# A change to a kernel

A Trainium2 kernel in raw Bass. Each change is traced through the code before it is run; then its result is given, and at the end why.

## The inputs

From the reference program:

~~~python
D_MODEL = 1024
BATCH = 1
SEQ = 1024
DEPTH = 1
DEC_BATCH = 8
DEC_SEQ = 1
PAST_LEN = 512
PAGE_SIZE = 128
BR_WIDTH = 512
N_BRANCH = 4
DN_HEADS = 4
DN_DK = 128
DN_DV = 128
DN_QKV = 2 * DN_HEADS * DN_DK + DN_HEADS * DN_DV
DN_CHUNK = 64
CONV_W = 4
LRU_WIDTH = 512
LRU_BLOCKS = 8
LRU_BW = LRU_WIDTH // LRU_BLOCKS
LRU_C = 8.0
FOX_HEADS = 4
FOX_HD = 128
Q_BLOCK = 128
FOX_F_BIAS = 3.0
MEM_TOKENS = 256
MEM_HEADS = 4
MEM_HD = 128
EPS = 1e-6
F32 = jnp.float32
IN_SIZES = (
    DN_QKV, DN_HEADS * DN_DV, DN_HEADS, DN_HEADS,
    LRU_WIDTH, LRU_WIDTH,
    FOX_HEADS * FOX_HD, FOX_HEADS * FOX_HD, FOX_HEADS * FOX_HD, FOX_HEADS, FOX_HEADS * FOX_HD,
    MEM_HEADS * MEM_HD, MEM_HEADS * MEM_HD,
    N_BRANCH * D_MODEL)
IN_OFFSETS = tuple(int(o) for o in np.cumsum(IN_SIZES)[:-1])
N_IN = int(sum(IN_SIZES))
FOX_F_OFF = int(sum(IN_SIZES[:9]))
kernel_name = 'hybrid_gdn_rglru_fox_mem_step'
~~~

The reference program's inputs, by name, type and shape:

~~~text
x_prompt: float32 [1, 1024, 1024]
x_sample: float32 [8, 1, 1024]
cache_fox_k: float32 [1, 40, 128, 4, 128]
cache_fox_v: float32 [1, 40, 128, 4, 128]
cache_fox_logf: float32 [1, 40, 128, 4]
cache_mem_k: float32 [1, 8, 256, 4, 128]
cache_mem_v: float32 [1, 8, 256, 4, 128]
state_dn: float32 [1, 8, 4, 128, 128]
state_dn_conv: float32 [1, 8, 3, 1536]
state_lru_h: float32 [1, 8, 512]
state_lru_conv: float32 [1, 8, 3, 512]
page_table: int32 [8, 4]
mem_prompt: float32 [1, 256, 1024]
norm_w: float32 [1, 1024]
w_in: float32 [1, 1024, 10252]
b_in: float32 [1, 10252]
dn_conv_w: float32 [1, 4, 1536]
dn_A_log: float32 [1, 4]
dn_dt_bias: float32 [1, 4]
dn_onorm_w: float32 [1, 128]
lru_conv_w: float32 [1, 4, 512]
lru_conv_b: float32 [1, 512]
lru_w_r: float32 [1, 8, 64, 64]
lru_b_r: float32 [1, 512]
lru_w_i: float32 [1, 8, 64, 64]
lru_b_i: float32 [1, 512]
lru_lambda: float32 [1, 512]
fox_qn_w: float32 [1, 128]
fox_kn_w: float32 [1, 128]
mem_norm_w: float32 [1, 1024]
w_mem_kv: float32 [1, 1024, 1024]
mem_qn_w: float32 [1, 128]
mem_kn_w: float32 [1, 128]
w_branch: float32 [1, 4, 512, 1024]
w_out: float32 [1, 1024, 1024]
~~~

## The kernel

This version passes the check below. Parts that the changes do not touch are left out, as marked.

~~~python
from contextlib import ExitStack
import concourse.bass as bass
from concourse import mybir
F32 = mybir.dt.float32
F32R = mybir.dt.float32r
I32 = mybir.dt.int32
I8 = mybir.dt.int8
ALU = mybir.AluOpType
ACT = mybir.ActivationFunctionType
AX = mybir.AxisListType
P = 128
D = 1024
KD = D // P
SEQ = 1024
NB = 8
TOK = SEQ + NB
G3 = TOK // 3
TT8 = SEQ // P
H = 4
# ... lines 20 to 23 left out
MEM = 256
# ... lines 25 to 46 left out
PROW = {}
# ... lines 48 to 54 left out
class Steps:
    def __init__(self, eng, sem, state):
        self.eng, self.sem, self.state = eng, sem, state
    def step(self, ins):
        ins.then_inc(self.sem, 1)
        self.state[0] += 1
    def wait(self):
        self.eng.wait_ge(self.sem, self.state[0])
    def do(self, ins):
        self.step(ins)
        self.wait()
def heads(ap):
    return ap.rearrange("p (h d) -> p h d", h=H)
# ... lines 68 to 72 left out
    for _ in range(3):
# ... lines 74 to 88 left out
class Kernel:
    def __init__(self, nc, ins, outs, ctx):
        self.nc, self.i, self.o, self.ctx = nc, ins, outs, ctx
        sb = lambda n, s, d=F32: ctx.enter_context(nc.sbuf_tensor(n, s, d))
        sem = lambda n: ctx.enter_context(nc.semaphore(n))
# ... lines 94 to 97 left out
        self.ident = sb("ident", [P, P])
# ... lines 99 to 106 left out
        self.ps = ctx.enter_context(nc.psum_tensor("ps", [P, 8, 512], F32))
        self.merged = sb("merged", [P, KD, TOK])
        self.OT_space = ExitStack()
        self.OT = self.OT_space.enter_context(nc.sbuf_tensor("branch_in", [P, H, TOK], F32))
# ... lines 111 to 122 left out
    def sem(self, name):
        s = self.nc.alloc_semaphore(name=name)
        self.stage.append(s)
        return s
# ... lines 127 to 132 left out
    def V(self, eng):
# ... lines 134 to 162 left out
    def split_lo(self, pool, upto):
        for t in range(self.at_lo, min(upto, len(self.tiles))):
            nk = self.tiles[t][1]
            pool.wait_ge(self.w_hi, t + 1)
            pool.tensor_tensor(self.wL[:, t % 2, 0:nk], self.raw[:, t % 2, 0:nk],
                               self.wH[:, t % 2, 0:nk].bitcast(F32), ALU.subtract).then_inc(self.w_lo, 1)
# ... lines 169 to 176 left out
        _, nk, _ = self.tiles[t]
# ... lines 178 to 191 left out
def setup(K):
    nc, i = K.nc, K.i
    with ExitStack() as c:
        sb = lambda n, s, d=F32: c.enter_context(nc.sbuf_tensor(n, s, d))
        X = sb("x_rows", [P, TT8 + 1, D])
        SQ = sb("x_square", [P, D])
        SS, RS, TM = sb("x_ss", [P, 9]), sb("x_rstd", [P, 9]), sb("x_tm", [P, 9])
# ... lines 199 to 224 left out
        with nc.Block(no_gpsimd_drain=True) as block:
            @block.sync
            def _(sp):
                for t in range(TT8):
                    sp.dma_start(X[:, t], i["x_prompt"][0, t * P:(t + 1) * P]).then_inc(x_in, 16)
                sp.dma_start(X[0:NB, TT8], i["x_sample"][:, 0]).then_inc(x_in, 16)
# ... lines 231 to 234 left out
            def _(pool):
                pool.memset(K.ident[:], 0.0).then_inc(made, 1)
# ... lines 237 to 242 left out
            def _(act):
# ... lines 244 to 248 left out
                for t in range(9):
                    n = P if t < TT8 else NB
                    act.activation(SQ[0:n], X[0:n, t], ACT.Square, accum_out=SS[0:n, t:t + 1]).then_inc(squared, 1)
# ... lines 252 to 256 left out
                act.activation(K.hbias[:], K.bias[:], ACT.Identity, scale=0.5).then_inc(tab, 1)
                act.activation(K.hpar[:], K.par[:], ACT.Identity, scale=0.5).then_inc(tab, 1)
# ... lines 259 to 262 left out
                for k in range(KD):
# ... lines 264 to 268 left out
                    act.activation(K.hH[:, k, SEQ:TOK], K.ps[:, q + 2, 0:NB], ACT.Identity, scale=w).then_inc(hi, 1)
            @block.vector
            def _(dve):
# ... lines 272 to 276 left out
                for t in range(9):
                    n = P if t < TT8 else NB
                    dve.tensor_scalar(X[0:n, t], X[0:n, t], RS[0:n, t:t + 1], None, ALU.mult).then_inc(scaled, 1)
                for k in range(KD):
# ... lines 281 to 286 left out
                    dve.scalar_tensor_tensor(K.hL[:, k, SEQ:TOK], K.ps[:, q + 2, 0:NB], w,
                                             K.hH[:, k, SEQ:TOK].bitcast(F32), ALU.mult,
                                             ALU.subtract).then_inc(lo, 1)
            @block.tensor
            def _(pe):
# ... lines 292 to 302 left out
                for k in range(KD):
# ... lines 304 to 309 left out
                    pe.transpose(K.ps[:, q + 2, 0:NB], X[0:NB, TT8, k * P:(k + 1) * P],
                                 K.ident[0:NB, 0:NB]).then_inc(xT, 1)
def small_columns(K):
# ... lines 313 to 315 left out
    with ExitStack() as c:
        sb = lambda n, s, d=F32: c.enter_context(nc.sbuf_tensor(n, s, d))
        W = sb("sw", [P, KD, M])
        WH, WL = sb("swH", [P, KD, M], F32R), sb("swL", [P, KD, M], F32R)
        col = sb("sw_cols", [M, 8])
        Z, T1, U, S, S2, SP = (sb(n, [M, TOK]) for n in ("sz", "st1", "su", "ss", "ss2", "ssp"))
# ... lines 322 to 327 left out
        K.rows_out = K.sem("rows_out")
        with nc.Block(no_gpsimd_drain=True) as block:
# ... lines 330 to 341 left out
            def _(sp):
# ... lines 343 to 360 left out
                sp.dma_start(K.d_lf, VT[0:NB, TT8, FF:FF + 4]).then_inc(K.rows_out, 16)
# ... lines 362 to 369 left out
            def _(act):
# ... lines 371 to 376 left out
                act.activation(Z[:].rearrange("p (a b) -> p a b", a=3), K.ps[0:M, 0:3, 0:G3], ACT.Identity,
                               scale=col[:, 3:4], bias=col[:, 4:5]).then_inc(z, 1)
# ... lines 379 to 382 left out
                act.activation(EX[:], SP[:, SEQ:TOK], ACT.Exp).then_inc(beta, 1)
# ... lines 384 to 389 left out
                act.activation(VT[0:NB, TT8], K.ps[0:NB, 4, 0:M], ACT.Identity).then_inc(out, 1)
            @block.vector
            def _(dve):
                v = K.V(dve)
                dve.wait_ge(split, 1)
                dve.tensor_tensor(WL[:], W[:], WH[:].bitcast(F32), ALU.subtract).then_inc(split, 1)
# ... lines 396 to 407 left out
            def _(pe):
# ... lines 409 to 421 left out
                pe.transpose(K.ps[0:NB, 4, 0:M], SP[:, SEQ:TOK], K.ident[0:M, 0:M]).then_inc(tr, 1)
def conv_tiles(K, t0, n, name, state0, par, silu, OUT, tag, prompt_out, sample_out):
# ... lines 424 to 426 left out
    with ExitStack() as c:
        sb = lambda n_, s, d=F32: c.enter_context(nc.sbuf_tensor(tag + n_, s, d))
# ... lines 429 to 436 left out
        with nc.Block(no_gpsimd_drain=True) as block:
# ... lines 438 to 469 left out
            def _(dve):
                v = K.V(dve)
                dve.wait_ge(padded, 1)
                for j in range(n + 1):
                    if j < n:
# ... lines 475 to 486 left out
                        for k in range(PAD):
                            v.wait()
                            v.step(dve.scalar_tensor_tensor(y, x[:, k:k + SEQ], tap(k, j), y, ALU.mult, ALU.add))
                            ins = dve.scalar_tensor_tensor(ys, st[:, k], tap(k, j), ys, ALU.mult, ALU.add)
                            if k == PAD - 1:
                                ins.then_inc(conv, 1)
# ... lines 493 to 510 left out
def gate_branch(K, t0, name, OT, tag):
    nc = K.nc
    with ExitStack() as c:
        sb = lambda n_, s, d=F32: c.enter_context(nc.sbuf_tensor(tag + n_, s, d))
        G, TH = sb("_gx", [P, 2, TOK]), sb("_gth", [P, 2, TOK])
        th, prod, hi = K.sem(tag + "_gth"), K.sem(tag + "_gprod"), K.sem(tag + "_ghi")
        with nc.Block(no_gpsimd_drain=True) as block:
# ... lines 518 to 524 left out
            def _(act):
                for j in range(5):
                    if j < 4:
# ... lines 528 to 533 left out
                        act.activation(G[:, j % 2].rearrange("p (a b) -> p a b", a=3), K.psum(t), ACT.Identity,
                                       scale=0.5, bias=K.hbias[:, b:b + 1]).then_inc(K.evac_act, 1)
                        act.wait_ge(*K.emptied(t))
                        act.activation(TH[:, j % 2], G[:, j % 2], ACT.Tanh).then_inc(th, 1)
                    if j >= 1:
                        act.wait_ge(prod, j)
                        act.activation(K.brH[:, j - 1], OT[:, j - 1], ACT.Identity).then_inc(hi, 1)
            @block.vector
            def _(dve):
                v = K.V(dve)
                for j in range(5):
                    if j < 4:
                        dve.wait_ge(th, j + 1)
                        v.do(dve.scalar_tensor_tensor(G[:, j % 2], TH[:, j % 2], 1.0, G[:, j % 2], ALU.add, ALU.mult))
                        dve.tensor_tensor(OT[:, j], G[:, j % 2], OT[:, j], ALU.mult).then_inc(prod, 1)
# ... lines 549 to 557 left out
def merge_branch(K, t0, n):
    nc = K.nc
    with ExitStack() as c:
        sb = lambda n_, s, d=F32: c.enter_context(nc.sbuf_tensor(f"m{n}" + n_, s, d))
        TH, TM = sb("_th", [P, 2, TOK]), sb("_tm", [P, 2, TOK])
        with nc.Block(no_gpsimd_drain=True) as block:
# ... lines 564 to 570 left out
            def _(act):
                for d in range(KD):
# ... lines 573 to 578 left out
                    act.activation(TH[:, d % 2].rearrange("p (a b) -> p a b", a=3), K.psum(t), ACT.Tanh,
                                   scale=0.5, bias=K.hbias[:, b:b + 1]).then_inc(K.evac_act, 1)
# ... lines 581 to 600 left out
def output(K, t0):
    nc, i = K.nc, K.i
    NE = D // P
    with ExitStack() as c:
        sb = lambda n_, s, d=F32: c.enter_context(nc.sbuf_tensor("o" + n_, s, d))
# ... lines 606 to 610 left out
        with nc.Block(no_gpsimd_drain=True) as block:
            @block.sync
            def _(sp):
# ... lines 614 to 625 left out
                sp.wait_ge(y, TT8 + 1)
                sp.dma_start(K.o["y_s"][:, 0], X[0:NB, TT8 % 2]).then_inc(y_out[TT8 % 2], 16)
# ... lines 628 to 631 left out
            def _(pool):
                for e in range(NE):
                    t = t0 + e
                    pool.wait_ge(K.w_hi, t + 1)
                    pool.tensor_tensor(WL[:, :, e * P:(e + 1) * P], K.raw[:, t % 2],
                                       WH[:, :, e * P:(e + 1) * P].bitcast(F32), ALU.subtract).then_inc(K.w_lo, 1)
            @block.scalar
            def _(act):
                for k in range(KD):
                    act.activation(K.hH[:, k], K.merged[:, k], ACT.Identity, scale=0.5).then_inc(hi, 1)
# ... lines 642 to 645 left out
            def _(dve):
                for k in range(KD):
                    dve.wait_ge(hi, k + 1)
                    dve.scalar_tensor_tensor(K.hL[:, k], K.merged[:, k], 0.5, K.hH[:, k].bitcast(F32), ALU.mult,
                                             ALU.subtract).then_inc(lo, 1)
# ... lines 651 to 693 left out
def delta_rule(K):
    nc = K.nc
    with ExitStack() as c:
        sb = lambda n_, s, d=F32: c.enter_context(nc.sbuf_tensor("d" + n_, s, d))
# ... lines 698 to 701 left out
        SS, RN, TM = sb("_ss", [P, 2 * H]), sb("_rn", [P, 2 * H]), sb("_tm", [P, 2 * H])
# ... lines 703 to 705 left out
        KN, QN, KT, QT, DT, W = hs("_kn"), hs("_qn"), hs("_kT"), hs("_qT"), hs("_dT"), hs("_w")
# ... lines 707 to 713 left out
        OS, OR, OM = sb("_os", [P, H]), sb("_or", [P, H]), sb("_om", [P, H])
        qkv = lambda r, h, cols: K.OT[:, h, cols] if r == 0 else K.merged[:, (r - 1) * H + h, cols]
        OT = K.OT
        made = K.sem("dn_masks")
        S = {n_: K.sem("dn_" + n_) for n_ in
             ("rows_in", "tok", "square", "scaled", "back", "backed", "gram", "nu", "diff", "decay", "w", "pool",
              "unit", "first", "firsted", "m1", "m1e", "dxy", "upd", "wT", "wTe", "u", "ue", "o", "osq", "on",
              "oT", "oTe", "ds", "state", "stg", "ge", "fin", "fine", "kd")}
# ... lines 722 to 725 left out
        with nc.Block(no_gpsimd_drain=True) as block:
# ... lines 727 to 739 left out
            def _(pool):
# ... lines 741 to 750 left out
                for ch in range(NCH):
# ... lines 752 to 761 left out
                    pool.tensor_tensor(W[:], W[:], DT[:], ALU.mult).then_inc(S["w"], 1)
# ... lines 763 to 770 left out
            def _(act):
                a = K.A(act)
                def pre(ch):
# ... lines 774 to 792 left out
                    act.activation(Y[q][:], mb(K.ident[:]), ACT.Identity).then_inc(S["first"], 1)
                for c0 in range(0, NCH, 2):
# ... lines 795 to 801 left out
                    for ch in (c0, c0 + 1):
                        act.wait_ge(S["wT"], ch + 1)
                        act.activation(NWT[:], B[0], ACT.Identity, scale=-1.0).then_inc(S["wTe"], 1)
# ... lines 805 to 809 left out
                        act.activation(OT[:, :, ch * CH:(ch + 1) * CH], B[4], ACT.Identity,
                                       scale=K.par[:, PROW["dn_onorm_w"]:PROW["dn_onorm_w"] + 1]).then_inc(S["oTe"], 1)
# ... lines 812 to 951 left out
def delta_decode(K):
    nc, i = K.nc, K.i
    S4 = [P, NB, H, P]
    with ExitStack() as c:
        sb = lambda n_, s, d=F32: c.enter_context(nc.sbuf_tensor("e" + n_, s, d))
        SD, KB, T = sb("_state", S4), sb("_row", S4), sb("_prod", S4)
        R = sb("_rows", [NB, 2, H, P])
        SS, RN, TM = sb("_ss", [NB, 2, H]), sb("_rn", [NB, 2, H]), sb("_tm", [NB, 2, H])
        SK, UU, O = sb("_sk", [P, NB, H]), sb("_u", [P, NB, H]), sb("_o", [P, NB, H])
        OR, OQ = sb("_or", [32, P]), sb("_oq", [32, P])
        OS, OR1, OM = sb("_os", [32, 1]), sb("_or1", [32, 1]), sb("_om", [32, 1])
        N = {x: K.sem("de_" + x) for x in ("s_in", "k_in", "q_in", "tr", "sq", "rows", "rows_out", "k_used",
                                           "new", "o", "oT", "osq", "on", "ob")}
        with nc.Block(no_gpsimd_drain=True) as block:
# ... lines 966 to 981 left out
            def _(pe):
# ... lines 983 to 988 left out
                pe.transpose(K.ps[0:32, 2, 0:P], O[:].rearrange("p b h -> p (b h)"), K.ident[:]).then_inc(N["oT"], 1)
                pe.wait_ge(N["on"], 1)
                pe.transpose(K.ps[:, 3, 0:32], OR[:], K.ident[0:32, 0:32]).then_inc(N["ob"], 1)
            @block.scalar
            def _(act):
# ... lines 994 to 996 left out
                act.activation(OQ[:], K.ps[0:32, 2, 0:P], ACT.Square, accum_out=OS[:]).then_inc(N["osq"], 1)
                act.wait_ge(N["ob"], 1)
                act.activation(K.OT[:, :, SEQ:TOK].rearrange("p h b -> p b h"),
                               K.ps[:, 3, 0:32].rearrange("p (b h) -> p b h", b=NB), ACT.Identity,
                               scale=K.par[:, PROW["dn_onorm_w"]:PROW["dn_onorm_w"] + 1])
            @block.vector
            def _(dve):
# ... lines 1004 to 1012 left out
                for r in range(2):
                    ins = dve.tensor_tensor(R[:, r], heads(K.ps[0:NB, r]),
                                            RN[:, r].unsqueeze(2).broadcast_to([NB, H, P]), ALU.mult)
                ins.then_inc(N["rows"], 1)
# ... lines 1017 to 1026 left out
                for b in range(NB):
                    for h in range(H):
                        v.step(dve.tensor_scalar(SD[:, b, h], SD[:, b, h], K.alpha[:, 0, h, b:b + 1], None, ALU.mult))
                        ins = dve.tensor_scalar(T[:, b, h], KB[:, b, h], UU[:, b, h:h + 1], None, ALU.mult)
                        if (b, h) != (NB - 1, H - 1):
                            v.step(ins)
                ins.then_inc(N["k_used"], 1)
# ... lines 1034 to 1043 left out
def lru(K):
    nc, i = K.nc, K.i
    with ExitStack() as c:
        sb = lambda n_, s, d=F32: c.enter_context(nc.sbuf_tensor("l" + n_, s, d))
# ... lines 1048 to 1051 left out
        N = {x: K.sem("lru_" + x) for x in ("zero", "w_in", "gates", "tr", "ti", "nla", "a", "th", "u", "root",
                                            "h", "hT", "hTe", "out", "lam", "lamu", "xg", "ps")}
        lam = K.par[:, PROW["lru_lambda"]:PROW["lru_lambda"] + H]
        with nc.Block(no_gpsimd_drain=True) as block:
# ... lines 1056 to 1085 left out
            def _(act):
                act.wait_ge(N["lam"], 1)
                act.activation(SM[:, 1], SM[:, 1], ACT.Exp).then_inc(N["lamu"], 1)
                for t in range(H):
# ... lines 1090 to 1097 left out
                    act.activation(A[:, t], A[:, t], ACT.Exp, scale=-1.0).then_inc(N["a"], 1)
# ... lines 1099 to 1104 left out
            def _(dve):
# ... lines 1106 to 1111 left out
                for t in range(H):
# ... lines 1113 to 1118 left out
                    dve.scalar_tensor_tensor(U[:, t], K.OT[:, t], 1.0, U[:, t], ALU.add, ALU.mult).then_inc(N["u"], 1)
# ... lines 1120 to 1127 left out
class RowTurns:
    BANK = 6
    def __init__(self, K, tag):
        self.K, self.tag = K, tag
        self.turned, self.moved = K.sem(tag + "_turned"), K.sem(tag + "_turn_moved")
# ... lines 1133 to 1135 left out
    def out(self, tile, src, dst, n):
        self.turns.append((tile, "out", src, dst, n, len(self.turns)))
        return len(self.turns)
# ... lines 1139 to 1142 left out
    def pe(self, pe, turn):
        K = self.K
        _, kind, src, dst, n, m = turn
# ... lines 1146 to 1154 left out
        last.then_inc(self.turned, 1)
    def act(self, act, turn):
        K = self.K
        _, kind, src, dst, n, m = turn
        act.wait_ge(self.turned, m + 1)
        if kind == "out":
            act.activation(dst, heads(K.ps[0:n, self.BANK]), ACT.Identity).then_inc(self.moved, 1)
# ... lines 1162 to 1164 left out
def project_tiles(K, t0, n, row, DST, tag, x=None, cols=TOK, turns=None, rows=None, stores=(), RQ=None,
# ... lines 1166 to 1170 left out
    with ExitStack() as c:
        sb = lambda n_, s, d=F32: c.enter_context(nc.sbuf_tensor(tag + n_, s, d))
# ... lines 1173 to 1176 left out
        if rows is not None:
            row_list, sizes, norm, after = rows
            nt = len(sizes)
            T = sb("_t", [P, H, P])
            SS, RN, TM = (sb(x_, [P, nt, H]) for x_ in ("_ss", "_rn", "_tm"))
        flat = lambda x_: x_[:].rearrange("p a h -> p (a h)")
        with nc.Block(no_gpsimd_drain=True) as block:
# ... lines 1184 to 1213 left out
            def _(pe):
                def norms(j):
                    pe.wait_ge(sq, j + 1)
                    for t in range(TT8):
                        q = j * TT8 + t
# ... lines 1219 to 1232 left out
            def _(dve):
                v = K.V(dve)
                if rows is not None:
                    v.step(dve.memset(SS[:], 1.0))
                    v.do(dve.memset(T[:], 1.0))
                    for j, m in enumerate(sizes):
# ... lines 1239 to 1243 left out
                    for j, m in enumerate(sizes):
# ... lines 1245 to 1248 left out
                if RQ is not None:
                    dve.wait_ge(sums, H)
                    v.do(dve.tensor_scalar(flat(QS), K.ps[:, 7, 0:H * TT8], 1.0 / P, EPS, ALU.mult, ALU.add))
                    rsqrt(v, flat(QS), flat(RQ), flat(QM))
                    v.do(dve.tensor_scalar(flat(RQ), flat(RQ), SCALE, None, ALU.mult))
def attend(K, KT, V, RQ, tag, fox):
# ... lines 1255 to 1260 stand in the diff
    R = NB * H
    KEYS = lambda b: 2 + 2 * b
    LOGF, MAX, EXP, TURN, VALUES, TAKE, NEW, LAST = 17, 18, 19, 20, (lambda b: 21 + b), 29, 30, 31
    keys_at = {KEYS(b): b for b in range(NB)}
    values_at = {VALUES(b): b for b in range(NB)}
# ... lines 1266 to 1279 stand in the diff
        SB = sb("_scores", [P, NP, NB, H])
        DLG = sb("_d_logits", [R, max(PW, H * P)])
        QR = DLG[0:NB, 0:H * P].rearrange("p (h d) -> p h d", h=H)
        DL = DLG[:, 0:PW]
        PC = sb("_p_cols", [P, NP, R])
        DM, DS = sb("_dm", [R, 1]), sb("_ds", [R, 1])
        OA = sb("_oa", [P, R])
        M = {x: K.sem(tag + "_d_" + x) for x in
             ("q", "qsq", "qr", "q_out", "qb0", "qb1", "k_in0", "k_in1", "used", "sc", "scT", "max", "exp", "p", "pT",
              "pTe", "v_in0", "v_in1", "o", "oa", "pg", "lf_in", "lfT", "lfs", "row_in", "newT", "newv")}
        if fox:
# ... lines 1291 to 1295 left out
        w_bc = K.qnw if fox else K.mqnw
        cache = ("cache_fox_k", "cache_fox_v") if fox else ("cache_mem_k", "cache_mem_v")
        per_load = 16 * (NP if fox else 1)
        BANK = K.ps[:, 7]
        with nc.Block(no_gpsimd_drain=True) as block:
            @block.sync
            def _(sp):
                def load_c(h):
                    if fox:
                        if h >= 2:
                            sp.wait_ge(N["rel"], TT8 * (h - 1))
                        sp.dma_start(C[:, h % 2], K.d_rows[1, h:h + 1].broadcast_to([P, SEQ])
                                     ).then_inc(N[f"c_in{h % 2}"], 16)
                def load(which, b):
                    src = i[cache[which]]
                    s = M[("k_in" if which == 0 else "v_in") + str(b % 2)]
                    if not fox:
# ... lines 1313 to 1327 left out
                if fox:
# ... lines 1329 to 1337 left out
                if fox:
# ... lines 1339 to 1357 left out
            def _(pool):
                if not fox:
                    return
                g = K.G(pool)
                g.do(pool.memset(MK[:], 0.0))
                pool.affine_select(out=MK[:], in_=MK[:], compare_op=ALU.is_ge, fill=NEG, base=0,
                                   pattern=[[-1, P]], channel_multiplier=1).then_inc(N["mask"], 1)
# ... lines 1365 to 1371 stand in the diff
            @block.tensor
# ... lines 1373 to 1403 stand in the diff
                        pe.wait_ge(M["lf_in"], 16 * R)
                        for g in range(NP):
                            last = pe.transpose(BANK[0:R, g * P:(g + 1) * P], LF[:, g].rearrange("p b h -> p (b h)"),
                                                K.ident[:])
                        last.then_inc(M["lfT"], 1)
                    if n == MAX:
                        pe.wait_ge(M["sc"], NB)
                        if fox:
                            pe.wait_ge(M["lfs"], 1)
                        for g in range(NP):
                            last = pe.transpose(BANK[0:R, g * P:(g + 1) * P], SB[:, g].rearrange("p b h -> p (b h)"),
                                                K.ident[:])
                        last.then_inc(M["scT"], 1)
                    if n == TURN:
                        pe.wait_ge(M["p"], 1)
                        for g in range(NP):
                            last = pe.transpose(BANK[:, g * R:(g + 1) * R], DL[:, g * P:(g + 1) * P],
                                                K.ident[0:R, 0:R])
                        last.then_inc(M["pT"], 1)
                    if n in values_at:
                        b = values_at[n]
                        pe.wait_ge(M["pTe"], 1)
# ... lines 1426 to 1432 left out
                    if n == NEW and fox:
                        pe.wait_ge(M["newv"], 1)
                        pe.wait_ge(M["oa"], 1)
                        pe.matmul(BANK[:, 0:R], V3[:], K.ident[0:R, 0:R], start=True, stop=True
                                  ).then_inc(M["newT"], 1)
                for h in range(H):
                    last = pe.transpose(BANK[0:NB, h * P:(h + 1) * P], K.OT[:, h, SEQ:TOK], K.ident[:])
                last.then_inc(M["q"], 1)
                scores(0)
# ... lines 1442 to 1452 stand in the diff
                if fox:
                    dve.wait_ge(N["mask"], 1)
# ... lines 1455 to 1488 stand in the diff
                    v.do(dve.tensor_scalar(QS[:], QS[:], 1.0 / P, EPS, ALU.mult, ALU.add))
                    rsqrt(v, QS[:], QN[:], QM[:])
                    v.do(dve.tensor_scalar(QN[:], QN[:], SCALE, None, ALU.mult))
                    v.do(dve.tensor_tensor(QR, heads(BANK[0:NB]), QN[:].unsqueeze(2).broadcast_to([NB, H, P]),
                                           ALU.mult))
# ... lines 1494 to 1504 left out
                def decode_sum_logf():
# ... lines 1506 to 1513 left out
                    v.do(dve.tensor_scalar(CC, CC, LN[:, 0:1], None, ALU.subtract))
                def decode_max():
                    dve.wait_ge(M["scT"], 1)
                    if fox:
                        v.do(dve.tensor_tensor(DL, BANK[0:R, 0:PW], CC, ALU.subtract))
# ... lines 1519 to 1527 left out
                def decode_normalise():
                    dve.wait_ge(M["exp"], 1)
                    if fox:
                        v.do(dve.tensor_tensor(DS[:], DS[:], SN[:, 1:2], ALU.add))
                    v.do(dve.reciprocal(DS[:], DS[:]))
                    dve.tensor_scalar(DL, DL, DS[:, 0:1], None, ALU.mult).then_inc(M["p"], 1)
                    if fox:
                        v.do(dve.tensor_tensor(SN[:, 2:3], SN[:, 1:2], DS[:], ALU.mult))
                        dve.tensor_scalar(V3[:], V3[:], SN[:, 2:3], None, ALU.mult).then_inc(M["newv"], 1)
                def decode_add_new():
                    dve.wait_ge(M["newT"], 1)
                    dve.wait_ge(M["oa"], 1)
                    v.do(dve.tensor_tensor(K.OT[:, :, SEQ:TOK].rearrange("p h b -> p b h"),
                                           OA[:].rearrange("p (b h) -> p b h", b=NB),
                                           BANK[:, 0:R].rearrange("p (b h) -> p b h", b=NB), ALU.add))
                logits(0)
# ... lines 1544 to 1550 stand in the diff
                        decode_keys(keys_at[n])
                    if n == LOGF and fox:
                        decode_sum_logf()
                    if n == MAX:
                        decode_max()
                    if n == EXP:
                        decode_normalise()
                    if n == LAST and fox:
                        decode_add_new()
            @block.scalar
            def _(act):
                a = K.A(act)
                def exps(n):
# ... lines 1564 to 1585 stand in the diff
                        last = act.activation(DL, DL, ACT.Exp, bias=DM[:], accum_out=DS[:])
                        if fox:
                            a.step(last)
                            last = act.activation(SN[:, 1:2], SN[:, 0:1], ACT.Exp, bias=DM[:])
                        last.then_inc(M["exp"], 1)
                    if n == TURN:
                        act.wait_ge(M["pT"], 1)
                        act.activation(PC[:].rearrange("p g r -> p (g r)"), BANK[:, 0:NP * R], ACT.Identity
                                       ).then_inc(M["pTe"], 1)
                    if n == TAKE:
                        act.wait_ge(M["o"], NB)
                        dst = K.OT[:, :, SEQ:TOK].rearrange("p h b -> p b h")
                        act.activation(OA[:].rearrange("p (b h) -> p b h", b=NB) if fox else dst,
                                       BANK[:, 0:R].rearrange("p (b h) -> p b h", b=NB), ACT.Identity
                                       ).then_inc(M["oa"], 1)
                act.wait_ge(M["q"], 1)
                act.activation(QR, heads(BANK[0:NB]), ACT.Square).then_inc(M["qsq"], 1)
                exps(0)
# ... lines 1604 to 1613 stand in the diff
    with ExitStack() as c:
        sb = lambda n_, s, d=F32: c.enter_context(nc.sbuf_tensor("y" + n_, s, d))
        X = sb("_x", [P, 2, D])
        SQ = sb("_sq", [P, D])
        SS, RS, TM = sb("_ss", [P, 2]), sb("_rs", [P, 2]), sb("_tm", [P, 2])
        x_in, sq, sc = K.sem("mem_in"), K.sem("mem_sq"), K.sem("mem_scaled")
        tr, hi, lo = K.sem("mem_tr"), K.sem("mem_hi"), K.sem("mem_lo")
        with nc.Block(no_gpsimd_drain=True) as block:
# ... lines 1622 to 1626 left out
            def _(act):
                act.wait_ge(x_in, 32)
                for t in range(2):
                    act.activation(SQ[:], X[:, t], ACT.Square, accum_out=SS[:, t:t + 1]).then_inc(sq, 1)
                    act.wait_ge(sq, t + 1)
                for k in range(KD):
                    act.wait_ge(tr, k + 1)
                    w = K.par[:, PROW["mem_norm_w"] + k:PROW["mem_norm_w"] + k + 1]
                    act.activation(MH[:, k], K.ps[:, k % 4, 0:MEM], ACT.Identity, scale=w).then_inc(hi, 1)
            @block.vector
            def _(dve):
                v = K.V(dve)
                dve.wait_ge(sq, 2)
                v.do(dve.tensor_scalar(SS[:], SS[:], 1.0 / D, EPS, ALU.mult, ALU.add))
                rsqrt(v, SS[:], RS[:], TM[:])
                for t in range(2):
                    dve.tensor_scalar(X[:, t], X[:, t], RS[:, t:t + 1], None, ALU.mult).then_inc(sc, 1)
                for k in range(KD):
                    dve.wait_ge(hi, k + 1)
                    w = K.par[:, PROW["mem_norm_w"] + k:PROW["mem_norm_w"] + k + 1]
                    dve.scalar_tensor_tensor(ML[:, k], K.ps[:, k % 4, 0:MEM], w, MH[:, k].bitcast(F32), ALU.mult,
                                             ALU.subtract).then_inc(lo, 1)
            @block.tensor
            def _(pe):
                pe.wait_ge(sc, 2)
                for k in range(KD):
                    if k >= 4:
                        pe.wait_ge(lo, k - 3)
                    for t in range(2):
                        last = pe.transpose(K.ps[:, k % 4, t * P:(t + 1) * P], X[:, t, k * P:(k + 1) * P], K.ident[:])
                    last.then_inc(tr, 1)
def build(nc, ins, outs):
    with ExitStack() as ctx:
        K = Kernel(nc, ins, outs, ctx)
        dram = lambda name, shape: nc.dram_tensor(name, shape, F32).ap()
        K.d_rows = dram("rows_g_c_beta", (3, H, SEQ))
        K.d_ab = dram("decode_alpha_beta_rows", (2, H, NB))
        K.d_lf = dram("decode_logf", (NB, H))
        K.d_qk = dram("decode_qk", (2, NB, H, P))
        K.d_q = dram("decode_q", (NB, H, P))
# ... lines 1667 to 1670 left out
        def plan_merge(n):
            at[f"merge{n}"] = len(K.tiles)
            wb = ins["w_branch"][0, n]
            for d in range(KD):
                a = OFF["gate"] + n * D + d * P
                K.plan(ins["w_in"][0, :, a:a + P].rearrange("(k p) c -> p k c", p=P), KD, "act")
# ... lines 1677 to 1689 left out
        for e in range(8):
            K.plan(ins["w_mem_kv"][0, :, e * P:(e + 1) * P].rearrange("(k p) c -> p k c", p=P), KD, "act")
# ... lines 1692 to 1695 left out
        for e in range(KD):
            K.plan(ins["w_out"][0, :, e * P:(e + 1) * P].rearrange("(k p) c -> p k c", p=P), KD, "act")
        def branch_end(t_gate, name, n, tag):
            with ExitStack() as c:
                K.brH = c.enter_context(nc.sbuf_tensor(tag + "_brH", [P, H, TOK], F32R))
                K.brL = c.enter_context(nc.sbuf_tensor(tag + "_brL", [P, H, TOK], F32R))
                gate_branch(K, t_gate, name, K.OT, tag)
# ... lines 1703 to 1706 left out
        conv_tiles(K, at["dn_qkv"], 12, "dn_conv_w", 0, K.hpar, True,
                   lambda j: K.OT[:, j] if j < H else K.merged[:, j - H], "ca", "dn_conv", "dn_conv_s")
# ... lines 1709 to 1711 left out
        conv_tiles(K, at["lru_x"], 4, "lru_conv_w", 12, K.par, False, lambda j: K.OT[:, j], "cb", "lru_conv",
                   "lru_conv_s")
        lru(K)
        branch_end(at["lru_g"], "lru_g", 1, "gb")
        sizes = [P] * TT8 + [NB]
        cols = lambda j: slice(j * P, j * P + sizes[j])
        rows_of = lambda p, s: [outs[p][0, 0, t * P:(t + 1) * P] for t in range(TT8)] + [outs[s][0, :, 0]]
# ... lines 1719 to 1727 stand in the diff
                        "p (t h d) -> p t h d", t=TT8, h=H)
                    k_rows = [KR[:, j] for j in range(TT8)] + [KS[:]]
                    turns = RowTurns(K, "fkr")
                    after = [turns.out(j // 5, KX[:, :, cols(j)], k_rows[j], n) for j, n in enumerate(sizes)]
                    w = K.par[:, PROW["fox_qn_w"]:PROW["fox_qn_w"] + 1]
                    for j, n in enumerate(sizes):
                        turns.back(2 + j // 5, k_rows[j], KX[:, :, cols(j)], n, w, j + 1)
                    project_tiles(K, at["fv"], 4, BROW["fv"], VX, "fv", turns=turns,
                                  rows=(k_rows, sizes, K.knw, after),
                                  stores=[((turns.normed, j + 1), d, k_rows[j])
                                          for j, d in enumerate(rows_of("fox_k", "fox_k_s"))])
                v_rows = [VR[:, j] for j in range(TT8)] + [VS[:]]
                turns = RowTurns(K, "fvr")
                after = [turns.out(j // 3, VX[:, :, cols(j)], v_rows[j], n) for j, n in enumerate(sizes)]
                project_tiles(K, at["fq"], 4, BROW["fq"], K.OT, "fq", turns=turns, RQ=RQ, preload=False,
                              stores=[((turns.moved, after[j]), d, v_rows[j])
                                      for j, d in enumerate(rows_of("fox_v", "fox_v_s"))])
            attend(K, KX, VR, RQ, "fa", True)
        branch_end(at["fg"], "fg", 2, "gc")
        with ExitStack() as c:
            sb = lambda n_, s, d=F32: c.enter_context(nc.sbuf_tensor(n_, s, d))
            KX, VX = sb("mem_kT", [P, H, MEM]), sb("mem_vT", [P, H, MEM])
            KR, VR = sb("mem_k_rows", [P, 2, H, P]), sb("mem_v_rows", [P, 2, H, P])
            RQ = sb("mem_rq", [P, H, TT8])
            with ExitStack() as c2:
                MH = c2.enter_context(nc.sbuf_tensor("memH", [P, KD, MEM], F32R))
                ML = c2.enter_context(nc.sbuf_tensor("memL", [P, KD, MEM], F32R))
                memory_norm(K, MH, ML)
                t = at["mem_kv"]
                project_tiles(K, t, 4, None, KX, "mk", x=(MH, ML), cols=MEM)
                project_tiles(K, t + 4, 4, None, VX, "mv", x=(MH, ML), cols=MEM)
# ... lines 1759 to 1761 left out
            v_after = [turns.out(1, VX[:, :, cols(j)], VR[:, j], P) for j in range(2)]
# ... lines 1763 to 1766 left out
            project_tiles(K, at["mq"], 4, BROW["mq"], K.OT, "mq", turns=turns, RQ=RQ, preload=False,
                          rows=([KR[:, j] for j in range(2)], [P, P], K.mknw, after),
                          stores=[((turns.normed, j + 1), tile("mem_k", j), KR[:, j]) for j in range(2)] +
                                 [((turns.moved, v_after[j]), tile("mem_v", j), VR[:, j]) for j in range(2)])
            attend(K, KX, VR, RQ, "ma", False)
# ... lines 1772 to 1786 left out
def kernel(**inputs):
# ... lines 1788 to 1791 left out
    arrays, ins, outs = {}, {}, {}
    for name in INS:
        a = np.ascontiguousarray(inputs[name])
        arrays["in_" + name] = a
        ins[name] = nc.dram_tensor("in_" + name, a.shape, mybir.dt.from_np(a.dtype), kind="ExternalInput").ap()
    for name, shape in OUTS:
        outs[name] = nc.dram_tensor("out_" + name, shape, F32, kind="ExternalOutput").ap()
# ... lines 1799 to 1801 left out
~~~

## The check

Each version is built for the chip and then run in the instruction-level simulator with its race detector on. The run must end, and the outputs must be finite and agree with the reference within bounds. A version can fail by a data race, a semaphore race, a deadlock, NaN or inf, wrong values, a read of memory that it has not written, or a refusal by the build. The simulator fills memory that was never written with NaN and refuses most reads of bytes that still belong to an earlier tile.

## Change 1, to the kernel above

~~~diff
--- before.py
+++ after.py
@@ -1255,6 +1255,11 @@
     nc, i = K.nc, K.i
     its = [(h, t) for h in range(H) for t in range(TT8)]
     nb = [t + 1 if fox else MEM // P for _, t in its]
+    UB = 4 if fox else MEM // P
+    units = [(n, b, min(UB, nb[n] - b)) for n in range(len(its)) for b in range(0, nb[n], UB)]
+    of_tile = [[u for u, x in enumerate(units) if x[0] == n] for n in range(len(its))]
+    halves = [(n, a, min(512, nb[n] * P - a)) for n in range(len(its)) for a in range(0, nb[n] * P, 512)]
+    half_of = [[x for x in range(len(halves)) if halves[x][0] == n] for n in range(len(its))]
     W = SEQ if fox else MEM
     NP = PAGES if fox else MEM // P
     PW = NP * P
@@ -1266,14 +1271,15 @@
     with ExitStack() as c:
         sb = lambda n_, s, d=F32: c.enter_context(nc.sbuf_tensor(tag + n_, s, d))
         LG = sb("_logits", [P, 2, W])
-        PT = sb("_pT", [P, W // P, P])
-        NM, RS = sb("_negmax", [P, 2]), sb("_sum", [P, 2])
+        PT = sb("_pT", [P, 2, UB, P])
+        OQ = sb("_o_rows", [P, 2, P])
+        NM, RS = sb("_negmax", [P, 2]), sb("_sum", [P, 4])
         if fox:
             C = K.borrowed(tag + "_c_bc", 2, [P, 2, SEQ])
             CR = sb("_c_rel", [P, 2, SEQ])
             MK = sb("_mask", [P, P])
-        N = {x: K.sem(tag + "_" + x) for x in ("c_in0", "c_in1", "rel", "mask", "s", "lg", "max", "exp", "p", "pT", "pTe",
-                                               "o", "oe")}
+        N = {x: K.sem(tag + "_" + x) for x in ("c_in0", "c_in1", "rel", "mask", "s", "lg", "max", "exp", "rs", "pT",
+                                               "pTe", "v", "od", "b", "oe")}
         KV = [K.borrowed(f"{tag}_kv{q}", q, [P, NP, H, P])[:] for q in range(2)]
         QB = sb("_qb", [P, 2, H * P])
         QS, QN, QM = sb("_qs", [NB, H]), sb("_qn", [NB, H]), sb("_qm", [NB, H])
@@ -1365,7 +1371,7 @@
                 for n, (h, t) in enumerate(its):
                     pool.wait_ge(N[f"c_in{h % 2}"], 16 * (h // 2 + 1))
                     if n >= 2:
-                        pool.wait_ge(N["lg"], n - 1)
+                        pool.wait_ge(N["lg"], half_of[n - 2][-1] + 1)
                     w = nb[n] * P
                     pool.tensor_scalar(CR[:, n % 2, 0:w], C[:, h % 2, 0:w], K.TK[:, t, 1, h:h + 1], None, ALU.subtract
                                        ).then_inc(N["rel"], 1)
@@ -1373,31 +1379,37 @@
             def _(pe):
                 def scores(n):
                     h, t = its[n]
-                    if n >= 2:
-                        pe.wait_ge(N["lg"], n - 1)
-                    w = nb[n] * P
-                    for a in range(0, w, 512):
-                        last = pe.matmul(K.ps[:, 2 * (n % 2) + a // 512, 0:min(512, w - a)],
-                                         K.OT[:, h, t * P:(t + 1) * P], KT[:, h, a:min(a + 512, w)],
-                                         start=True, stop=True)
-                    last.then_inc(N["s"], 1)
-                def turn(n):
-                    pe.wait_ge(N["p"], n + 1)
-                    if n >= 1:
-                        pe.wait_ge(N["pTe"], n)
-                    for b in range(nb[n]):
-                        last = pe.transpose(K.ps[:, 4 + b // 4, (b % 4) * P:(b % 4 + 1) * P],
-                                            LG[:, n % 2, b * P:(b + 1) * P], K.ident[:])
+                    for x in half_of[n]:
+                        _, a, w = halves[x]
+                        if x >= 3:
+                            pe.wait_ge(N["lg"], x - 2)
+                        pe.matmul(K.ps[:, x % 3, 0:w], K.OT[:, h, t * P:(t + 1) * P], KT[:, h, a:a + w],
+                                  start=True, stop=True).then_inc(N["s"], 1)
+                def turn(u):
+                    n, b0, k = units[u]
+                    pe.wait_ge(N["exp"], n + 1)
+                    if u >= 2:
+                        pe.wait_ge(N["pTe"], u - 1)
+                    for b in range(k):
+                        last = pe.transpose(K.ps[:, 4 + u % 2, b * P:(b + 1) * P],
+                                            LG[:, n % 2, (b0 + b) * P:(b0 + b + 1) * P], K.ident[:])
                     last.then_inc(N["pT"], 1)
-                def values(n):
+                def values(u):
+                    n, b0, k = units[u]
                     h, t = its[n]
-                    pe.wait_ge(N["pTe"], n + 1)
+                    pe.wait_ge(N["pTe"], u + 1)
+                    if n >= 1 and b0 == 0:
+                        pe.wait_ge(N["od"], n)
+                    for b in range(k):
+                        last = pe.matmul(K.ps[:, 6, 0:P], PT[:, u % 2, b], V[:, b0 + b, h],
+                                         start=(b0 + b == 0), stop=(b0 + b == nb[n] - 1))
+                    last.then_inc(N["v"], 1)
+                def turn_back(n):
+                    pe.wait_ge(N["od"], n + 1)
                     if n >= 1:
                         pe.wait_ge(N["oe"], n)
-                    for b in range(nb[n]):
-                        last = pe.matmul(K.ps[:, 6, 0:P], V[:, b, h], PT[:, b], start=(b == 0),
-                                         stop=(b == nb[n] - 1))
-                    last.then_inc(N["o"], 1)
+                    pe.transpose(K.ps[:, 3, 0:P], OQ[:, n % 2], K.ident[:]
+                                 ).then_inc(N["b"], 1)
                 def decode(n):
                     if n == LOGF and fox:
                         pe.wait_ge(M["qr"], 1)
@@ -1442,11 +1454,16 @@
                 for n in range(len(its)):
                     if n + 1 < len(its):
                         scores(n + 1)
-                    if n >= 1:
-                        values(n - 1)
-                    turn(n)
+                    for u in of_tile[n]:
+                        turn(u)
+                        if u >= 1:
+                            values(u - 1)
+                    if n >= 2:
+                        turn_back(n - 2)
                     decode(n)
-                values(len(its) - 1)
+                values(len(units) - 1)
+                turn_back(len(its) - 2)
+                turn_back(len(its) - 1)
             @block.vector
             def _(dve):
                 v = K.V(dve)
@@ -1455,34 +1472,28 @@
                 def logits(n):
                     h, t = its[n]
                     w = nb[n] * P
-                    dve.wait_ge(N["s"], n + 1)
                     if n >= 2:
-                        dve.wait_ge(N["pT"], n - 1)
-                    q = 2 * (n % 2)
+                        dve.wait_ge(N["pT"], of_tile[n - 2][-1] + 1)
                     lg = LG[:, n % 2, 0:w]
                     rq = RQ[:, h, t:t + 1]
                     if fox:
                         dve.wait_ge(N["rel"], n + 1)
-                        m = min(w, 512)
-                        ins = dve.scalar_tensor_tensor(lg[:, 0:m], K.ps[:, q, 0:m], rq, CR[:, n % 2, 0:m], ALU.mult,
-                                                       ALU.subtract)
-                        if w > 512:
-                            v.step(ins)
-                            ins = dve.scalar_tensor_tensor(lg[:, 512:w], K.ps[:, q + 1, 0:w - 512], rq,
-                                                           CR[:, n % 2, 512:w], ALU.mult, ALU.subtract)
+                    for x in half_of[n]:
+                        _, a, m = halves[x]
+                        dve.wait_ge(N["s"], x + 1)
+                        if fox:
+                            ins = dve.scalar_tensor_tensor(lg[:, a:a + m], K.ps[:, x % 3, 0:m], rq,
+                                                           CR[:, n % 2, a:a + m], ALU.mult, ALU.subtract)
+                        else:
+                            ins = dve.tensor_scalar(lg[:, a:a + m], K.ps[:, x % 3, 0:m], rq, None, ALU.mult)
                         ins.then_inc(N["lg"], 1)
-                        dve.wait_ge(N["lg"], n + 1)
+                    dve.wait_ge(N["lg"], half_of[n][-1] + 1)
+                    if fox:
                         v.do(dve.tensor_tensor(lg[:, w - P:w], lg[:, w - P:w], MK[:], ALU.add))
-                    else:
-                        dve.tensor_scalar(lg, K.ps[:, q, 0:w], rq, None, ALU.mult).then_inc(N["lg"], 1)
-                        dve.wait_ge(N["lg"], n + 1)
                     dve.tensor_reduce(NM[:, n % 2:n % 2 + 1], lg, AX.X, ALU.max, negate=True).then_inc(N["max"], 1)
-                def normalise(n):
-                    w = nb[n] * P
+                def invert_sum(n):
                     dve.wait_ge(N["exp"], n + 1)
-                    v.do(dve.reciprocal(RS[:, n % 2:n % 2 + 1], RS[:, n % 2:n % 2 + 1]))
-                    dve.tensor_scalar(LG[:, n % 2, 0:w], LG[:, n % 2, 0:w], RS[:, n % 2:n % 2 + 1], None, ALU.mult
-                                      ).then_inc(N["p"], 1)
+                    dve.reciprocal(RS[:, n % 4:n % 4 + 1], RS[:, n % 4:n % 4 + 1]).then_inc(N["rs"], 1)
                 def decode_queries():
                     dve.wait_ge(M["qsq"], 1)
                     v.do(dve.tensor_reduce(QS[:], QR, AX.X, ALU.add))
@@ -1544,7 +1555,7 @@
                 for n in range(len(its)):
                     if n + 1 < len(its):
                         logits(n + 1)
-                    normalise(n)
+                    invert_sum(n)
                     if n == 0:
                         decode_queries()
                     if n in keys_at:
@@ -1564,22 +1575,25 @@
                     w = nb[n] * P
                     act.wait_ge(N["max"], n + 1)
                     act.activation(LG[:, n % 2, 0:w], LG[:, n % 2, 0:w], ACT.Exp, bias=NM[:, n % 2:n % 2 + 1],
-                                   accum_out=RS[:, n % 2:n % 2 + 1]).then_inc(N["exp"], 1)
-                def turned(n):
-                    act.wait_ge(N["pT"], n + 1)
-                    if n >= 1:
-                        act.wait_ge(N["o"], n)
-                    w = nb[n]
-                    k = min(w, 4)
-                    ins = act.activation(PT[:, 0:k], heads(K.ps[:, 4])[:, 0:k], ACT.Identity)
-                    if w > 4:
-                        ins = act.activation(PT[:, 4:w], heads(K.ps[:, 5])[:, 0:w - 4], ACT.Identity)
-                    ins.then_inc(N["pTe"], 1)
+                                   accum_out=RS[:, n % 4:n % 4 + 1]).then_inc(N["exp"], 1)
+                def turned(u):
+                    k = units[u][2]
+                    act.wait_ge(N["pT"], u + 1)
+                    if u >= 2:
+                        act.wait_ge(N["v"], u - 1)
+                    act.activation(PT[:, u % 2, 0:k], heads(K.ps[:, 4 + u % 2])[:, 0:k], ACT.Identity
+                                   ).then_inc(N["pTe"], 1)
+                def divide(n):
+                    act.wait_ge(N["v"], of_tile[n][-1] + 1)
+                    act.wait_ge(N["rs"], n + 1)
+                    if n >= 2:
+                        act.wait_ge(N["b"], n - 1)
+                    act.activation(OQ[:, n % 2], K.ps[:, 6, 0:P], ACT.Identity,
+                                   scale=RS[:, n % 4:n % 4 + 1]).then_inc(N["od"], 1)
                 def out(n):
                     h, t = its[n]
-                    act.wait_ge(N["o"], n + 1)
-                    act.activation(K.OT[:, h, t * P:(t + 1) * P], K.ps[:, 6, 0:P], ACT.Identity
-                                   ).then_inc(N["oe"], 1)
+                    act.wait_ge(N["b"], n + 1)
+                    act.activation(K.OT[:, h, t * P:(t + 1) * P], K.ps[:, 3, 0:P], ACT.Identity).then_inc(N["oe"], 1)
                 def decode(n):
                     if n == EXP:
                         act.wait_ge(M["max"], 1)
@@ -1604,10 +1618,15 @@
                 for n in range(len(its)):
                     if n + 1 < len(its):
                         exps(n + 1)
-                    turned(n)
-                    if n >= 1:
-                        out(n - 1)
+                    for u in of_tile[n]:
+                        turned(u)
+                        if n >= 1 and u == of_tile[n][0]:
+                            divide(n - 1)
+                    if n >= 2:
+                        out(n - 2)
                     decode(n)
+                divide(len(its) - 1)
+                out(len(its) - 2)
                 out(len(its) - 1)
 def memory_norm(K, MH, ML):
     nc, i = K.nc, K.i
@@ -1719,9 +1738,10 @@
         with ExitStack() as c:
             sb = lambda n_, s: c.enter_context(nc.sbuf_tensor(n_, s, F32))
             KX = sb("fox_kT", [P, H, TOK])
-            VR, VS = sb("fox_v_rows", [P, TT8, H, P]), sb("fox_v_new_rows", [NB, H, P])
+            VR = sb("fox_v_rows", [P, TT8, H, P])
             RQ = sb("fox_rq", [P, H, TT8])
-            with nc.sbuf_tensor("fox_vT", [P, H, TOK], F32) as VX:
+            with nc.sbuf_tensor("fox_vT", [P, H, TOK], F32) as VX, \
+                    nc.sbuf_tensor("fox_v_new_rows", [NB, H, P], F32) as VS:
                 with nc.sbuf_tensor("fox_k_new_rows", [NB, H, P], F32) as KS:
                     project_tiles(K, at["fk"], 4, BROW["fk"], KX, "fk")
                     KR = K.OT[:].rearrange("p h t -> p (h t)")[:, 0:SEQ * H].rearrange(
~~~

### Trace

1. Hunks in order.
   - Tables `units`, `of_tile`, `halves`, `half_of`; `UB` is 4 (fox) or 2.
   - `PT` becomes `[P, 2, UB, P]`; `OQ` is new; `RS` has four columns; semaphores `p`, `o` give way to `rs`, `v`, `od`, `b`.
   - Pool's wait on `lg` is recounted.
   - PE: scores in banks 0-2, turns in 4/5 per unit, values accumulate in bank 6 as [query, d], `turn_back` in bank 3.
   - PE loop and tail.
   - DVE: `logits` per half, `invert_sum` replaces `normalise`.
   - DVE loop.
   - ACT: `turned(u)`, `divide`, `out` from bank 3.
   - ACT loop and tail.
   - `VS` moves into the `fox_vT` scope.

2. Tables. For fox, t=0..3 gives one half and one unit; t=4..7 gives two of each. Per head that is 12, so 48 halves and 48 units. Tile 4 has units 4 (b0=0, k=4) and 5 (b0=4, k=1), and halves 4 (512 wide) and 5 (128). Mem has 32 of each, with w=256, k=2. All widths are at most one bank, and unit and half indices run consecutively from 0.

3. Algebra and operands. `pe.matmul(K.ps[:, 6, 0:P], PT[:, u % 2, b], V[:, b0 + b, h], ...)` has a stationary operand [keys, queries] and a moving operand [keys, d], so bank 6 holds [query, d]. `RS` is one sum per query partition, so `scale=RS[:, n % 4:n % 4 + 1]` divides the right rows. Turning `OQ` gives [d, query], the layout of `K.OT[:, h, ...]`. The DVE instruction has one PSUM tensor and `CR` in SBUF, which is legal; ACT reads PSUM and writes SBUF.

4. Scores banks. Half x waits `lg >= x-2`, meaning halves 0..x-3 are read; the previous user of bank x%3 is half x-3. x=5 waits 3, so half 2 has left bank 2. x=47 waits 45, so half 44 is gone. Bank 3 is no longer used for scores. Each half increments `s`, and DVE waits `s >= x+1` before its read. Ordered.

5. `LG`, `NM` and `CR`. `logits(n)` overwrites slot n%2 after `pT` reaches the last unit of n-2 plus one. Those transposes waited `exp >= n-1`, so `exps(n-2)` has read `NM` and finished with `LG`. With `normalise` removed, does anything still read `LG` after the turns? No. The mask add and reduction wait `lg >= half_of[n][-1] + 1`, covering both halves. Pool overwrites `CR` after the last half of n-2; for n=6 that is half 5, `lg >= 6`.

6. Turn buffers. `turn(u)` waits `pTe >= u-1`, which is `turned(u-2)`, the previous reader of bank 4+u%2. `turned(u)` waits `v >= u-1`, which is `values(u-2)`, the previous reader of `PT[:, u % 2]`. At u=5: `pTe >= 4`, `v >= 4`. Both close.

7. Bank 6. The group starts at block 0 and stops at nb-1, across two units when t>=4. Could a transpose between the units clear its bits? The Trainium skill's PSUM page limits a first matmul's clearing to its own bank and quadrants; the intervening transposes go to banks 3-5. `divide(n - 1)` waits for the tile's last `v`, and the next first unit, that of tile n, waits `od >= n`. No read overlaps a write.

8. `OQ` and bank 3. `divide(n)` waits `b >= n-1`, so `turn_back(n-2)` has read that `OQ` slot. `turn_back(n)` waits `od >= n+1` and `oe >= n`, so the slot is filled and bank 3 was emptied by `out(n-1)`.

9. `RS`. `exps(n)` writes column n%4; the earlier user is `divide(n-4)`. PE runs `turn_back(n-4)`, which waits `od >= n-3`, in iteration n-2, before `scores(n)` in n-1; `s`, `logits(n)` and `max` carry that order to `exps(n)`. The reciprocal waits `exp`, and `divide` waits `rs`. A two-slot `RS` would have been the doubt; four slots and this chain dispose of it.

10. Circular waits, start. PE issues scores 0 and 1, then `turn(0)` needs `exp>=1`, supplied by `exps(0)`. Iteration 1: `turn(1)`, then `values(0)` with `pTe>=1`. ACT iteration 1: `turned(1)`, then `divide(0)` with `v>=1`, `rs>=1`. Iteration 2: `turn(2)`, then `values(1)` with `od>=1`, then `turn_back(0)`. ACT does `out(0)` after `divide(1)`. No cycle.

11. Middle, tile 4. PE: `turn(4)`, `values(3)`, `turn(5)`, `values(4)`, which needs `od>=4`. ACT: `turned(4)`, then `divide(3)` needs `v>=4`, already issued as `values(3)`, `rs>=4` from DVE iteration 3 and `b>=2` from PE iteration 3. It then reaches `turned(5)`, which needs `v>=4`. `scores(5)` needs at most `lg>=5`, i.e. half 4 of tile 4, produced in DVE iteration 3. Progress holds.

12. Tail. Iteration 31 does `turn_back(29)`, `divide(30)`, `out(29)`. Then `values(last)`, `divide(31)` (`b>=30`, met), `turn_back(30)` (`od>=31`, `oe>=30`), `out(30)`, `turn_back(31)` (`oe>=31`), `out(31)`. Mem has `od>=31` before its last values, given by `divide(30)`.

13. Decode steps. `decode_max` at 18 waits for PE's end of iteration 18; that needs `divide(17)` and `rs>=18`, from DVE iteration 17. `decode_normalise` at 19 waits for ACT's end of 19, needing `rs>=19`, from iteration 18. `decode_add_new` at 31 waits on PE's 30. Bank 7 is touched by none of the new code, and its own printed `M` waits stand.

14. Space. Fox: `PT` stays at 4096 bytes, `OQ` adds 1024, `RS` 8 before padding, and `VS` gives back 2048 during attend. Mem: `PT` grows 1024 and `OQ` 1024, with the fox-only tensors absent. Small growth; the total cannot be formed.

15. `VS` lifetime. Its last printed uses are `v_rows` and the `fox_v_s` store in the `fq` projection, inside the scope; `attend` does not receive it. Does the store's DMA finish before the bytes are reused? The waits ending `project_tiles` are left out. `KS` is stored by the `fv` projection and freed directly after it, and that projection's `K.OT`-resident `KR` is rewritten by `fq`, which points to stores awaited within the call.

16. Stale names. Printed code no longer uses `N["p"]` or `N["o"]`; `M["p"]` and `M["o"]` are separate. SP's left-out lines cannot be checked. Two more semaphores are a small rise.

17. Weighing. No fault is met on the printed lines. The riskiest new access is the next tile's start in bank 6 while ACT may still read it, closed by `pe.wait_ge(N["od"], n)`. The residual risk is the freed `VS` and its unseen store wait. The forecast is a pass.

Verdict before the run: it passes the check (chance of passing: 87 in 100).

### Result

The version passed the check.

## Why change 1 passed

A near version failed with a data race:

~~~text
PsumBankConflict: PSUM bank conflict (core 0): PE WRITE(ps) and the earlier Activation READ(ps) both use PSUM bank 6, partitions 0-31, and nothing orders them: the earlier instruction is Activation instruction #467 and engine PE is only synchronized with Activation instructions through #466.
Prior Instruction I-12252 : ACT Activation wait:S[fa_rs]>=1 out=[dt.float32@fa_o_rows_set:[[256, 128], [1, 128]]] in=[dt.float32@ps_set+3072:[[4096, 128], [1, 128]], 0, dt.float32@fa_sum_set:[[4, 128], [1, 1]], 0] func=ActivationFunctionType.Identity  update:S[fa_od]++1
[cut]
~~~

From that version to this one (the hunks that bear on the fault; 3 others are left out):

~~~diff
--- before.py
+++ after.py
@@ -1378,12 +1380,10 @@
                 def scores(n):
                     h, t = its[n]
-                    if n >= 2:
-                        pe.wait_ge(N["lg"], n - 1)
-                    w = nb[n] * P
-                    for a in range(0, w, 512):
-                        last = pe.matmul(K.ps[:, 2 * (n % 2) + a // 512, 0:min(512, w - a)],
-                                         K.OT[:, h, t * P:(t + 1) * P], KT[:, h, a:min(a + 512, w)],
-                                         start=True, stop=True)
-                    last.then_inc(N["s"], 1)
+                    for x in half_of[n]:
+                        _, a, w = halves[x]
+                        if x >= 3:
+                            pe.wait_ge(N["lg"], x - 2)
+                        pe.matmul(K.ps[:, x % 3, 0:w], K.OT[:, h, t * P:(t + 1) * P], KT[:, h, a:a + w],
+                                  start=True, stop=True).then_inc(N["s"], 1)
                 def turn(u):
                     n, b0, k = units[u]
@@ -1399,15 +1399,15 @@
                     h, t = its[n]
                     pe.wait_ge(N["pTe"], u + 1)
-                    if n >= 2 and b0 == 0:
-                        pe.wait_ge(N["od"], n - 1)
+                    if n >= 1 and b0 == 0:
+                        pe.wait_ge(N["od"], n)
                     for b in range(k):
-                        last = pe.matmul(K.ps[:, 6, (n % 2) * P:(n % 2 + 1) * P], PT[:, u % 2, b], V[:, b0 + b, h],
+                        last = pe.matmul(K.ps[:, 6, 0:P], PT[:, u % 2, b], V[:, b0 + b, h],
                                          start=(b0 + b == 0), stop=(b0 + b == nb[n] - 1))
                     last.then_inc(N["v"], 1)
                 def turn_back(n):
                     pe.wait_ge(N["od"], n + 1)
-                    if n >= 2:
-                        pe.wait_ge(N["oe"], n - 1)
-                    pe.transpose(K.ps[:, 6, (2 + n % 2) * P:(3 + n % 2) * P], OQ[:, n % 2], K.ident[:]
+                    if n >= 1:
+                        pe.wait_ge(N["oe"], n)
+                    pe.transpose(K.ps[:, 3, 0:P], OQ[:, n % 2], K.ident[:]
                                  ).then_inc(N["b"], 1)
                 def decode(n):
@@ -1592,11 +1589,10 @@
                     if n >= 2:
                         act.wait_ge(N["b"], n - 1)
-                    act.activation(OQ[:, n % 2], K.ps[:, 6, (n % 2) * P:(n % 2 + 1) * P], ACT.Identity,
+                    act.activation(OQ[:, n % 2], K.ps[:, 6, 0:P], ACT.Identity,
                                    scale=RS[:, n % 4:n % 4 + 1]).then_inc(N["od"], 1)
                 def out(n):
                     h, t = its[n]
                     act.wait_ge(N["b"], n + 1)
-                    act.activation(K.OT[:, h, t * P:(t + 1) * P], K.ps[:, 6, (2 + n % 2) * P:(3 + n % 2) * P],
-                                   ACT.Identity).then_inc(N["oe"], 1)
+                    act.activation(K.OT[:, h, t * P:(t + 1) * P], K.ps[:, 3, 0:P], ACT.Identity).then_inc(N["oe"], 1)
                 def decode(n):
                     if n == EXP:
~~~

The easiest break is bank 6. `divide` reads it on ACT while PE's next tile is ready to accumulate there. The line that holds is `pe.wait_ge(N["od"], n)` under `if n >= 1 and b0 == 0`: tile n's first value matmul starts only after `divide(n - 1)` has finished.

The near version alternated column ranges `(n % 2) * P` and waited `od >= n - 1` only from n = 2. Disjoint columns still share a bank, and a bank conflict ignores columns. The PSUM page says so of bank and quadrant, and the message applies it to bank 6, partitions 0-31. The reported ACT read carries `wait:S[fa_rs]>=1`, updates `fa_od` and starts at `ps_set+3072`, which is 6 × 512: `divide(0)`. The PE write is likely tile 1's first `values`, which had no `od` wait there. PE was synchronised only through #466, one short of #467.

The turn back also left bank 6. It now writes `K.ps[:, 3, 0:P]`, guarded by `oe >= n`, and `out` reads bank 3. Scores free that bank by cycling `x % 3`, with `lg >= x - 2` before each reuse.

On a chip. No chip run of this version is shown, and a pass in the simulator leaves that open.

The trace in hindsight. The forecast was right. Steps 7 and 8 decided it: `od >= n` for bank 6, and `oe >= n` for bank 3.

Step 7 is false in "the intervening transposes go to banks 3-5". Between tile 20's two units, `decode(20)` also transposes into bank 7, and `scores(22)` puts matmuls in banks 0-2. None touches bank 6, so its conclusion stands.

Step 13 is false in "that needs `divide(17)` and `rs>=18`". PE's iteration 18 runs tile 17's values and `turn_back(16)`, both needing `od >= 17`: `divide(16)` and `rs >= 17`, from DVE iteration 16.

Step 15 rested on left-out waits and a guess from `KS`, and step 16 on unseen SP lines. The pass settles these, and step 14's space, for the checker.

To carry over. When a change lets one engine read part of a PSUM bank while PE fills another part of it, check that a wait orders the accesses by bank and quadrant; separate columns do not.
